# A change to a kernel

A Trainium2 kernel in raw Bass. Each change is traced through the code before it is run; then its result is given, and at the end why.

## The inputs

From the reference program:

~~~python
D_MODEL = 1024
BATCH = 1
SEQ = 512
DEPTH = 1
DEC_BATCH = 8
DEC_SEQ = 1
PAST_LEN = 4096
PAGE_SIZE = 128
A_WIDTH = D_MODEL
A_GROUPS = 8
A_GROUP_DIM = A_WIDTH // A_GROUPS
A_CHUNK = 128
B_DK = 128
B_DV = 128
B_HEADS = D_MODEL // B_DV
B_QK = B_HEADS * B_DK
B_V = B_HEADS * B_DV
C_QKV = 2 * B_QK + B_V
B_CONV = 4
B_CHUNK = 64
N_MEM = 256
M_HEADS = 4
M_HEAD_DIM = D_MODEL // M_HEADS
M_Q = M_HEADS * M_HEAD_DIM
N_GROUPS = 4
EXP_PER_GROUP = 8
N_EXPERTS = N_GROUPS * EXP_PER_GROUP
TOP_K = 2
D_EXPERT = 512
EPS = 1e-6
PROJ_SIZES = (A_WIDTH, A_WIDTH, C_QKV, B_V, B_HEADS, B_HEADS, M_Q, 3 * D_MODEL)
PROJ_WIDTH = 2 * A_WIDTH + C_QKV + B_V + 2 * B_HEADS + M_Q + 3 * D_MODEL
kernel_name = 'hybrid_gmlp_gdn_memxattn_hiermoe_step'
F32 = jnp.float32
~~~

The reference program's inputs, by name, type and shape:

~~~text
x_prompt: float32 [1, 512, 1024]
x_sample: float32 [8, 1, 1024]
mem_prompt: float32 [1, 256, 1024]
cache_mem_k: float32 [1, 8, 256, 4, 256]
cache_mem_v: float32 [1, 8, 256, 4, 256]
state_gdn: float32 [1, 8, 8, 128, 128]
state_conv: float32 [1, 8, 3, 3072]
norm_mix: float32 [1, 1024]
w_in: float32 [1, 1024, 10256]
b_gate: float32 [1, 3072]
w_s: float32 [1, 8, 128, 128]
b_s: float32 [1, 8, 128]
norm_a_v: float32 [1, 1024]
w_conv: float32 [1, 4, 3072]
a_log: float32 [1, 8]
dt_bias: float32 [1, 8]
norm_gdn_out: float32 [1, 128]
norm_mem: float32 [1, 1024]
w_mem_kv: float32 [1, 1024, 2048]
w_o: float32 [1, 1024, 1024]
norm_ffn: float32 [1, 1024]
w_router_group: float32 [1, 1024, 4]
b_router_group: float32 [1, 4]
w_router_expert: float32 [1, 1024, 32]
b_router_expert: float32 [1, 32]
w_exp_gate: float32 [1, 4, 8, 1024, 512]
w_exp_up: float32 [1, 4, 8, 1024, 512]
w_exp_down: float32 [1, 4, 8, 512, 1024]
norm_final: float32 [1024]
~~~

## The kernel

This version passes the check below. Parts that the changes do not touch are left out, as marked.

~~~python
from contextlib import ExitStack
import numpy as np
import concourse.bass as bass
from concourse import mybir
F32 = mybir.dt.float32
F32R = mybir.dt.float32r
BF16 = mybir.dt.bfloat16
I32 = mybir.dt.int32
ALU = mybir.AluOpType
ACT = mybir.ActivationFunctionType
AX = mybir.AxisListType
D = 1024
SEQ = 512
NS = 8
T = SEQ + NS
HALF = T // 2
KD = D // 128
NM = 256
NH = 8
MH = 4
CH = 128
NCH = SEQ // CH
BLK = 256
NG, EPG = 4, 8
NE = NG * EPG
DE = 512
CAP = 64
TT, NT = 104, 5
EPS = 1e-6
NPAIR = NE // 2
SC = 2 * KD
BLOCKS = [("av", 4), ("au", 4), ("mk", 4), ("mv", 4), ("ga", 4), ("qm", 4), ("gb", 4), ("z", 4),
          ("gc", 4), ("qkv", 12), ("wo", 4)]
BLOCK_KIND = [name for name, n in BLOCKS for _ in range(n)]
FIRST_BLOCK = {name: BLOCK_KIND.index(name) for name, _ in BLOCKS}
NBLK = len(BLOCK_KIND)
WO_BLOCK = FIRST_BLOCK["wo"]
WO_TILE = 2 * WO_BLOCK
# ... lines 39 to 79 left out
def make_schedule():
    after = {}
# ... lines 82 to 106 left out
    out = [("x_sumsq",)]
    for j in range(WO_TILE):
        out.append(("tile", j))
# ... lines 110 to 120 stand in the diff
for _e in SCHEDULE:
    _k = {"s_score": ("s_score",), "s_value": ("s_value",), "l2_sum": ("l2_sum",)}.get(_e[0], _e)
    if _e[0] in ("x_sumsq", "m_sumsq", "a_sumsq", "a_turn", "a_mix", "ba", "cumsum", "s_score", "s_cols",
                 "s_value", "s_back", "l2_sum", "l2_spread", "l2_s", "p_score", "p_turn", "p_value", "sd_bcast", "sd_state", "sd_ktok",
                 "sd_utok", "sd_outer") and _k not in SIDE:
        SIDE[_k] = len(SIDE)
NO_SIDE_MM = (("s_score",), ("s_value",), ("l2_sum",))
SIDE_MM = {_e: 1 + sum(SIDE[_f] < SIDE[_e] and _f not in NO_SIDE_MM for _f in SIDE) for _e in SIDE}
# ... lines 129 to 133 left out
def build_step(nc, a, o):
    ctx = ExitStack()
    with ctx:
        def sem(name):
            return ctx.enter_context(nc.semaphore(name))
# ... lines 139 to 141 left out
        at = 0
# ... lines 143 to 148 left out
        def place(name, shape, region, off=0, dt=F32):
            return nc.alloc_sbuf_tensor_at(name, shape, dt, offset=base + 4 * (words[region] + off))
# ... lines 151 to 159 left out
        rstd = fixed("rstd", [128, T])
# ... lines 161 to 181 left out
        def param(name, i=None, n=1):
            x, y = PARAM[name]
            return params[:, x:y] if i is None else params[:, x + i:x + i + n]
        x_in = place("x_in", [128, KD, T], "RA")
        x_sq = place("x_sq", [128, KD, T], "RA", 8 * T)
# ... lines 187 to 201 left out
        mem_h = place("mem_h", [128, KD, NM], "M", 0, F32R)
        mem_l = place("mem_l", [128, KD, NM], "M", 2048, F32R)
# ... lines 204 to 208 left out
        h2 = place("h2", [128, KD, T], "ZG")
        ht_h = place("ht_h", [128, KD, T], "HT", 0, F32R)
        ht_l = place("ht_l", [128, KD, T], "HT", 8 * T, F32R)
        dl = [[place(f"dl{h}_{n}", [128, 4, 128], "HT", (11 * h + n) * 512) for n in range(11)]
              for h in range(2)]
        h2p = [place(f"h2p{i}", [TT, NT, D], "HT", i * NT * D // 2, BF16) for i in range(3)]
        h2r = [place(f"h2r{i}", [TT, D], "HT", 3 * NT * D // 2 + i * D) for i in range(2)]
        y_hi = place("y_hi", [128, D], "HT", 3 * NT * D // 2 + 2 * D, F32R)
        y_lo = place("y_lo", [128, D], "HT", 3 * NT * D // 2 + 3 * D, F32R)
        mem = place("mem", [128, KD, NM], "CQ")
# ... lines 219 to 227 left out
        mk = place("mk", [128, KD, NM], "MKV")
# ... lines 229 to 237 left out
        w_r_h = place("w_r_h", [128, KD, NG + NE], "MKV", 288, F32R)
        w_r_l = place("w_r_l", [128, KD, NG + NE], "MKV", 576, F32R)
        raw = [place(f"raw{i}", [128, KD, BLK], "RAW", 2048 * i) for i in range(2)]
        w_h = [place(f"w_h{i}", [128, KD, BLK], "SPL", 4096 * i, F32R) for i in range(2)]
        w_l = [place(f"w_l{i}", [128, KD, BLK], "SPL", 4096 * i + 2048, F32R) for i in range(2)]
        k_tok = place("k_tok", [NS, NH, 128], "RAW")
# ... lines 244 to 249 stand in the diff
        e_down = [place("e_down0", [128, DE // 128, D], "RA", 8192), place("e_down1", [128, DE // 128, D], "RAW", 8192)]
        moe_at = [0]
# ... lines 252 to 268 left out
        rank = moe_buf("rank", [TT, NT, NE + 2])
# ... lines 270 to 286 left out
        fill = moe_z("fill", [1, 8])
        pp = [ctx.enter_context(nc.psum_tensor(f"pp{i}", [128, 2, 512], F32)) for i in range(4)]
        side = pp[3]
# ... lines 290 to 296 stand in the diff
        psum_free = [sem(f"psum_free{i}") for i in range(3)]
        tile_act = sem("tile_act")
        sq_ready, rstd_ready = sem("sq_ready"), sem("rstd_ready")
        h_norm, h_hi, h_lo = sem("h_norm"), sem("h_hi"), sem("h_lo")
        side_mm, side_free = sem("side_mm"), sem("side_free")
# ... lines 302 to 329 left out
        x1_ready = sem("x1_ready")
        router_mm, ht_mm, ht_hi, ht_lo = sem("router_mm"), sem("ht_mm"), sem("ht_hi"), sem("ht_lo")
# ... lines 332 to 334 left out
        ed_loaded = [sem(f"ed_loaded{i}") for i in range(2)]
        sc_free = sem("sc_free")
        sel_ready, pair_w_ready, gather_mm, xt_ready = (sem(n) for n in ("sel_ready", "pair_w_ready",
                                                                         "gather_mm", "xt_ready"))
        slot_w_ready, y_hi_ready = sem("slot_w_ready"), sem("y_hi_ready")
# ... lines 340 to 346 stand in the diff
        act_chain = sem("act_chain")
        QKV_DONE = 2 * NBLK
# ... lines 349 to 357 left out
        def out_of_psum(eng, j):
            eng.wait_ge(psum_free[j % 3], j // 3 + 1)
        @block.sync
        def _(sp):
# ... lines 362 to 366 left out
            def load_kv(n):
                if n >= 4:
                    sp.wait_ge(kv_used, n - 3)
                src = a["cache_k"][n] if n < NS else a["cache_v"][n - NS]
                sp.dma_start(kv_ring[:, n % 4, :], src).then_inc(kv_loaded[n % 4], 16)
            def pair(w, e, n):
                return a[w][bass.ds(e, n)].rearrange("o p (k n) -> p o k n", o=n, n=DE if w != "w_down" else D)
            def load_pair(e, used=None):
# ... lines 375 to 392 stand in the diff
            sp.dma_start(ws_t[:], a["ws_t"].rearrange("p (k n) -> p k n", k=NH)).then_inc(ws_loaded, 16)
            sp.dma_start(bs_row[:], a["bs"].rearrange("p (k n) -> p k n", k=NH)).then_inc(ws_loaded, 16)
            for ev in SCHEDULE:
                if ev[0] == "tile":
# ... lines 397 to 404 left out
                    if j == 31:
                        for i in range(29, 32):
                            out_of_psum(sp, i)
                        sp.dma_start(o["mk"].rearrange("p (k n) -> p k n", k=KD), mk[:]).then_inc(out_mem, 16)
# ... lines 409 to 417 left out
                    if j == QKV_TILE - 1:
                        sp.wait_ge(side_free, SIDE[("p_value", MH - 1)] + 1)
# ... lines 420 to 459 left out
            rounds = sp.value_load(n_rounds[0:1, 0:1], min_val=1, max_val=9)
# ... lines 461 to 474 left out
        def _(pe):
            mm = nc.tensor.matmul
            def begin(ev):
                n = SIDE[ev]
                if n:
                    pe.wait_ge(side_free, n)
# ... lines 481 to 488 left out
            def tile(j):
# ... lines 490 to 495 left out
                if j >= WO_TILE + 3:
                    pe.wait_ge(x1_ready, j - WO_TILE - 2)
# ... lines 498 to 504 stand in the diff
                    for k in range(KD):
                        for m_, w_ in ((mem_h, w_h), (mem_h, w_l), (mem_l, w_h)):
                            last = mm(ps[:, 0, 0:BLK], m_[:, k, ms], w_[s][:, k, :],
                                      start=(n == 0), stop=(n == 3 * KD - 1))
                            n += 1
                    last.then_inc(tile_mm, 1)
                    return
                cs = slice(i * 128, (i + 1) * 128)
                if what == "mk":
                    moving = [(ps[:, 0, 0:NM], slice(0, NM))]
                    xh, xl = mem_h, mem_l
                else:
# ... lines 517 to 522 stand in the diff
                                      start=(k == 0 and q == 0), stop=(k == KD - 1 and q == 2))
                last.then_inc(tile_mm, 1)
            def delta(c):
# ... lines 526 to 534 left out
                def four(hh, out, lhs, rhs):
                    for u in range(4):
                        last = mm(out[:, u, :], lhs(4 * hh + u, u), rhs(4 * hh + u, u), start=True, stop=True)
                    return last
# ... lines 539 to 576 left out
                if c == 0:
                    pe.wait_ge(side_free, len(SIDE))
                    for i in range(3):
                        pe.wait_ge(psum_free[i], WO_TILE // 3)
# ... lines 581 to 588 left out
                for l in range(6):
                    def m_t(hh):
# ... lines 591 to 594 left out
                        return four(hh, bank[hh][2], lambda h, u: dl[hh][1][:, u, :],
                                    lambda h, u: dl[hh][2][:, u, :])
                    def t_x(hh):
# ... lines 598 to 605 stand in the diff
                    each(f"tx{l}", t_x)
                def wk(hh):
                    wd(hh, "tu5")
                    wa(hh, "vb")
                    return four(hh, bank[hh][3], lambda h, u: dl[hh][5][:, u, :],
                                lambda h, u: dl[hh][3][:, u, :])
# ... lines 612 to 662 left out
            def experts(n, j):
# ... lines 664 to 687 left out
                for t in range(NT):
                    one = sel[j][:, t, :, :].rearrange("p a n -> p (a n)")
                    dst = pp[2][:, 0, t * TT:(t + 1) * TT] if t < 4 else pp[2][:, 1, 0:TT]
# ... lines 691 to 710 left out
            for ev in SCHEDULE:
# ... lines 712 to 801 left out
                elif e == "p_score":
                    begin(ev)
                    h = ev[1]
                    for c in range(NCH):
                        dst = side[:, c // 2, (c % 2) * NM:(c % 2 + 1) * NM]
# ... lines 807 to 864 left out
                elif e in ("sd_ktok", "sd_utok"):
                    begin(ev)
                    if e == "sd_utok":
                        pe.wait_ge(sd_u, 1)
                    for h in range(NH):
                        src = s_u[:, h, :] if e == "sd_utok" else qkv[:, NH + h, SEQ:T]
                        last = nc.tensor.transpose(side[0:NS, h // 4, (h % 4) * 128:(h % 4 + 1) * 128], src,
# ... lines 872 to 883 stand in the diff
                    delta(ev[1])
                elif e == "o_sum":
                    for hh in range(2):
                        pe.wait_ge(delta_dve[hh], dve_at(hh, NCH - 1, "s"))
                    for h in range(NH):
                        pe.wait_ge(on_sq, h + 1)
                        for hf in range(2):
                            last = mm(pp[0][0:16, hf, 0:HALF], const("pick")[:, 15 - h:31 - h],
# ... lines 892 to 902 left out
                elif e == "f_sumsq":
                    pe.wait_ge(x1_ready, 8)
                    sum_rows(pp[3], h2, sq_ready, 16, T).then_inc(fin_mm, 1)
                elif e == "router":
                    pe.wait_ge(wr_split, 1)
                    pe.wait_ge(h_lo, 32)
                    for t in range(NT):
# ... lines 910 to 922 stand in the diff
                            last = nc.tensor.transpose(
                                pp[1 + t % 3][0:TT, k // 4, (k % 4) * 128:(k % 4 + 1) * 128],
                                h2[:, k, t * TT:(t + 1) * TT], const("ident"))
                        last.then_inc(ht_mm, 1)
                elif e == "rank":
# ... lines 928 to 937 left out
                elif e == "moe":
                    pe.wait_ge(ht_lo, NT)
                    pe.wait_ge(rounds_set, 1)
                    rounds = pe.value_load(n_rounds[0:1, 0:1], min_val=1, max_val=9)
# ... lines 942 to 946 left out
                    pe.wait_ge(y_out, rounds * NPAIR + 1)
# ... lines 948 to 951 left out
        def _(act):
# ... lines 953 to 958 left out
            def split_hi(b):
                act.wait_ge(raw_loaded[b % 2], 16 * (b // 2 + 1))
                if b >= 2:
                    act.wait_ge(tile_mm, 2 * (b - 1))
                fn(w_h[b % 2][:], raw[b % 2][:], ACT.Copy).then_inc(hi_ready, 1)
            def squares(dst, src, done):
                for k in range(KD):
# ... lines 966 to 971 stand in the diff
                what, t = kind(j)
                b = j // 2
                if j % 2 == 0 and b + 1 < (WO_BLOCK if b < WO_BLOCK else NBLK) and b + 1 != WO_BLOCK + 1:
# ... lines 975 to 978 left out
                if what in ("av", "au"):
                    act.wait_ge(tile_mm, j + 1)
                    dst = av if what == "av" else au
                    fn(whole(dst[:, t, :]), ps, ACT.Gelu_apprx_tanh).then_inc(psum_free[j % 3], 1)
                elif what in ("ga", "gc"):
                    act.wait_ge(tile_mm, j + 1)
                    fn(ps, ps, ACT.Sigmoid, bias=param("b_gate", t + (16 if what == "gc" else 0)))\
                        .then_inc(tile_act, 1)
                elif what == "gb":
                    act.wait_ge(tile_mm, j + 1)
                    fn(whole(zg[:, t, :]), ps, ACT.Sigmoid, bias=param("b_gate", t + 8))\
                        .then_inc(psum_free[j % 3], 1)
                elif what == "z":
                    act.wait_ge(tile_mm, j + 1)
                    fn(ps, ps, ACT.Silu).then_inc(tile_act, 1)
                elif what == "qkv":
                    act.wait_ge(tile_mm, j + 1)
# ... lines 996 to 1001 left out
                    fn(whole(xpad[t % 2][:, 3:3 + T]), ps, ACT.Copy).then_inc(conv_copy, 1)
                    if t >= 2:
                        act.wait_ge(conv_silu, t - 1)
                    fn(whole(cacc[t % 2][:, :]), ps, ACT.Copy, scale=param("w_conv", 4 * t + 3))\
                        .then_inc(psum_free[j % 3], 1)
# ... lines 1007 to 1020 stand in the diff
                    for k in range(KD):
                        act.wait_ge(h_norm, k + 1)
                        fn(ht_h[:, k, :], x_in[:, k, :], ACT.Copy).then_inc(h_hi, 1)
                elif e == "m_sumsq":
                    act.wait_ge(mem_loaded, 16)
                    squares(mem_sq, mem, sq_ready)
                    act.wait_ge(side_mm, SIDE_MM[ev])
                    root_mean(side, D, NM).then_inc(side_free, 1)
                    for k in range(KD):
                        act.wait_ge(h_norm, 8 + k + 1)
                        fn(mem_h[:, k, :], mem[:, k, :], ACT.Copy).then_inc(h_hi, 1)
                elif e == "a_sumsq":
                    act.wait_ge(side_mm, SIDE_MM[ev])
                    root_mean(side, D, T).then_inc(side_free, 1)
                elif e == "a_turn":
                    act.wait_ge(side_mm, SIDE_MM[ev])
                    fn(av_tok[:, ev[1], :].rearrange("p (a n) -> p a n", a=2), side[:], ACT.Copy)\
                        .then_inc(side_free, 1)
                elif e == "ba":
                    act.wait_ge(wba_loaded, 16)
                    fn(w_ba_h[:], w_ba[:], ACT.Copy).then_inc(wba_hi, 1)
# ... lines 1042 to 1095 left out
                elif e == "delta":
# ... lines 1097 to 1117 left out
                    for hh in range(2):
                        wp(hh, "turn_u")
                        fn(dl[hh][2][:], bank[hh][2], ACT.Copy).then_inc(delta_act[hh], 1)
                    for hh in range(2):
                        wp(hh, "wk")
                        fn(dl[hh][9][:], bank[hh][3], ACT.Copy, scale=-1.0).then_inc(delta_act[hh], 1)
                    for hh in range(2):
                        wp(hh, "uu")
                        fn(dl[hh][10][:], bank[hh][0], ACT.Copy).then_inc(delta_act[hh], 1)
                elif e == "o_sum":
                    for hh in range(2):
                        act.wait_ge(delta_dve[hh], dve_at(hh, NCH - 1, "s"))
                        act.wait_ge(delta_pe[hh], pe_at(hh, NCH - 1, "ss"))
                    act.wait_ge(sd_o, 1)
                    for h in range(NH):
                        if h >= 4:
                            act.wait_ge(on_mm, h - 3)
                        fn(osq[h % 4][:], qkv[:, h, :], ACT.Square).then_inc(on_sq, 1)
                    act.wait_ge(on_mm, NH)
# ... lines 1137 to 1146 stand in the diff
                    act.wait_ge(wr_loaded, 16)
                    fn(w_r_h[:], w_r[:], ACT.Copy).then_inc(wr_hi, 1)
                elif e == "f_sumsq":
                    for k in range(KD):
                        act.wait_ge(x1_ready, k + 1)
                        fn(h2[:, k, :], x1[:, k, :], ACT.Square).then_inc(sq_ready, 1)
                    act.wait_ge(fin_mm, 1)
# ... lines 1154 to 1172 stand in the diff
                    def tokens(n):
                        act.wait_ge(gather_mm, n + 1)
                        fn(xt[:].rearrange("p (a k) n -> p a (k n)", a=2), pp[0][:], ACT.Copy).then_inc(xt_ready, 1)
                    tokens(0)
                    with act.Fori(0, rounds) as r:
                        with act.Fori(0, NPAIR // 2) as p:
                            for j in range(2):
                                n = (r * (NPAIR // 2) + p) * 2 + j
# ... lines 1181 to 1184 left out
                                fn(sel_t[j][:, 4 * TT:T], pp[2][:, 1, 0:TT], ACT.Copy).then_inc(selt_out, 1)
                                tokens(n + 1)
                                act.wait_ge(at_mm, n + 1)
                                fn(act_t[:].rearrange("p a n -> p (a n)"), pp[1][:, 0, :], ACT.Copy)\
                                    .then_inc(at_out, 1)
                                act.wait_ge(slot_w_ready, n + 1)
                                for hf in range(2):
                                    act.wait_ge(y_mm, n * 2 + hf + 1)
                                    fn(y_hi[:, hf * 512:(hf + 1) * 512], pp[2][:, hf, :], ACT.Copy,
# ... lines 1194 to 1200 stand in the diff
        @block.gpsimd
        def _(pool):
            tt = nc.gpsimd.tensor_tensor
            pool.wait_ge(const_in, 32)
            for ev in SCHEDULE:
# ... lines 1206 to 1232 left out
                elif e == "x_sumsq":
                    pool.wait_ge(ws_loaded, 32)
                    tt(ws_t[:], ws_t[:], const("triu").rearrange("p (o n) -> p o n", o=1)
                       .to_broadcast([128, NH, CH]), ALU.mult).then_inc(ws_masked, 1)
                elif e == "ba":
                    pool.wait_ge(wba_hi, 1)
                    tt(w_ba_l[:], w_ba[:], w_ba_h[:].bitcast(F32), ALU.subtract).then_inc(wba_split, 1)
                elif e == "sd_outer":
                    h = ev[1]
                    if h == 0:
                        pool.wait_ge(side_free, SIDE[("sd_state",)] + 1)
                    tt(s0[:, h, :, :], s0[:, h, :, :], s_bc[:, 1, :, h:h + 1].to_broadcast([128, NS, 128]),
                       ALU.mult).then_inc(sd_dec, 1)
                elif e == "m_split":
                    pool.wait_ge(wr_hi, 1)
                    tt(w_r_l[:], w_r[:], w_r_h[:].bitcast(F32), ALU.subtract).then_inc(wr_split, 1)
        @block.vector
        def _(dve):
            tt = nc.vector.tensor_tensor
            ts_ = nc.vector.tensor_scalar
            stt = nc.vector.scalar_tensor_tensor
# ... lines 1254 to 1259 left out
            def weights_lo(b):
                dve.wait_ge(hi_ready, b + 1)
                tt(w_l[b % 2][:], raw[b % 2][:], w_h[b % 2][:].bitcast(F32), ALU.subtract).then_inc(lo_ready, 1)
            def normed(dst, src, gain, n, done):
# ... lines 1264 to 1269 stand in the diff
                    tt(lo[:, k, :], src[:, k, :], hi[:, k, :].bitcast(F32), ALU.subtract).then_inc(h_lo, 1)
            def tile(j):
                what, t = kind(j)
                b = j // 2
                if j % 2 == 0 and b + 1 < (WO_BLOCK if b < WO_BLOCK else NBLK) and b + 1 != WO_BLOCK + 1:
                    weights_lo(b + 1)
                ps = pp[j % 3][:, :, 0:HALF]
                free = psum_free[j % 3]
                def whole(x):
                    return x.rearrange("p (a n) -> p a n", a=2)
                if what in ("mk", "mv", "qm", "wo"):
                    dve.wait_ge(tile_mm, j + 1)
                if what == "mk":
                    copy(mk[:, t, :], pp[j % 3][:, 0, 0:NM]).then_inc(free, 1)
# ... lines 1284 to 1295 left out
                elif what == "gc":
                    dve.wait_ge(tile_act, 16 + t + 1)
                    dve.wait_ge(side_free, SIDE[("p_value", t // 2)] + 1)
                    tt(whole(qc[:, t, :]), ps, whole(qc[:, t, :]), ALU.mult).then_inc(free, 1)
                elif what == "qkv":
                    out_of_psum(dve, j)
                    c_, x_ = cacc[t % 2], xpad[t % 2]
# ... lines 1303 to 1309 left out
                elif what == "wo":
                    dve.wait_ge(xres_loaded, 16)
                    tt(whole(x1[:, t, :]), ps, whole(x_res[:, t, :]), ALU.add).then_inc(x1_ready, 1)
            dve.wait_ge(const_in, 32)
            for ev in SCHEDULE:
                e = ev[0]
# ... lines 1316 to 1329 stand in the diff
                elif e == "a_mix":
                    g = ev[1]
                    if g == 0:
# ... lines 1333 to 1335 left out
                        link(tt(s_tmp[:], av[:, :, SEQ:T],
                                param("ws00").rearrange("p (g o) -> p g o", o=1).to_broadcast([128, NH, NS]), ALU.mult))
# ... lines 1338 to 1341 left out
                    tt(au[:, g:g + 2, 0:SEQ], side[:], au[:, g:g + 2, 0:SEQ], ALU.mult).then_inc(side_free, 1)
                elif e == "ba":
                    dve.wait_ge(side_mm, SIDE_MM[ev])
                    copy(ba[:, 0:4, :].rearrange("p c n -> p (c n)"), side[:, 0, 0:64])
                    copy(ba[0:NS, 4, :], side[0:NS, 0, 64:80]).then_inc(side_free, 1)
                    dve.wait_ge(side_free, SIDE[ev] + 1)
# ... lines 1348 to 1428 left out
                elif e == "sd_bcast":
# ... lines 1430 to 1438 left out
                    copy(s_qk[:].rearrange("p h b -> p (h b)"), side[:, 1, 0:NS * NH]).then_inc(side_free, 1)
                elif e == "sd_state":
                    dve.wait_ge(side_free, SIDE[("sd_bcast",)] + 1)
# ... lines 1442 to 1450 left out
                    tt(qkv[:, 0:NH, SEQ:T], s_qk[:], s_tmp[:], ALU.add).then_inc(side_free, 1)
                elif e == "sd_utok":
                    dve.wait_ge(side_mm, SIDE_MM[ev])
                    copy(u_tok[:].rearrange("p h n -> p (h n)").rearrange("p (a n) -> p a n", a=2), side[0:NS])\
                        .then_inc(side_free, 1)
                elif e == "sd_outer":
                    h = ev[1]
                    def diag(h):
                        if h >= 2:
                            dve.wait_ge(side_mm, SIDE_MM[("sd_outer", h - 2)])
                        tt(u_diag[h % 2][:], u_tok[:, h:h + 1, :].to_broadcast([NS, NS, 128]),
                           const("ident", NS)[:, 0:NS].rearrange("p (c o) -> p c o", o=1)
                           .to_broadcast([NS, NS, 128]), ALU.mult).then_inc(sd_diag, 1)
                    if h == 0:
                        dve.wait_ge(side_free, SIDE[("sd_utok",)] + 1)
                        diag(0)
                    if h + 1 < NH:
# ... lines 1468 to 1474 stand in the diff
                    if h == 0:
                        nc.vector.memset(small[:, 0, 1:2], 0.0).then_inc(sd_o, 1)
                elif e == "delta":
# ... lines 1478 to 1494 left out
                    for hh in range(2):
# ... lines 1496 to 1498 left out
                        tt(dl[hh][1][:], bank[hh][1], dl[hh][1][:], ALU.mult).then_inc(delta_dve[hh], 1)
                    for hh in range(2):
                        wp(hh, "kk")
                        dve.wait_ge(delta_dve[hh], dve_at(hh, c, "bs"))
                        tt(dl[hh][1][:], bank[hh][2], dl[hh][1][:], ALU.mult).then_inc(delta_dve[hh], 1)
# ... lines 1504 to 1508 left out
                    for hh in range(2):
                        link(tt(dl[hh][0][:], dl[hh][0][:], wide(const("triu")), ALU.mult))
                        wp(hh, "kq")
                        tt(dl[hh][0][:], bank[hh][3], dl[hh][0][:], ALU.mult).then_inc(delta_dve[hh], 1)
                    for hh in range(2):
                        wa(hh, "eg")
                        tt(dl[hh][8][:], qkv[:, 4 * hh:4 * hh + 4, cs], dl[hh][8][:], ALU.mult)\
                            .then_inc(delta_dve[hh], 1)
                    for l in range(6):
                        x, y = CONST["merge"]
                        mask = consts[:, x + l * 128:x + (l + 1) * 128]
                        for hh in range(2):
                            wp(hh, f"mt{l}")
# ... lines 1522 to 1528 stand in the diff
                        copy(qkv[:, 4 * hh:4 * hh + 4, cs], bank[hh][1]).then_inc(delta_dve[hh], 1)
                    for hh in range(2):
                        wp(hh, "ss")
# ... lines 1532 to 1540 left out
                elif e == "o_sum":
                    for hh in range(2):
                        dve.wait_ge(delta_dve[hh], dve_at(hh, NCH - 1, "s"))
                    for h in range(NH):
                        tt(zg[:, h, :], qkv[:, h, :], zg[:, h, :], ALU.mult).then_inc(on_z, 1)
                elif e == "o_spread":
# ... lines 1547 to 1554 left out
                    z = zg[:, h, :].rearrange("p (a n) -> p a n", a=2)
                    tt(z, pp[1 + h % 3][:, :, 0:HALF], z, ALU.mult).then_inc(on_mul, 1)
                    if h:
# ... lines 1558 to 1571 stand in the diff
                            param("b_router")[0:TT].rearrange("p (o n) -> p o n", o=1)
                            .to_broadcast([TT, NT, NG + NE]), ALU.add))
                    gl = lg[:, :, 0:NG]
# ... lines 1575 to 1594 left out
                    tt(r8[:, :, 4:8, 1], gl, wide(g_top, 4), ALU.subtract).then_inc(lg_ready, 1)
# ... lines 1596 to 1607 left out
                    def over_groups(x):
                        return x[:].rearrange("p t (o x) -> p t o x", o=1).to_broadcast([TT, NT, NG, EPG])
                    link(tt(comb[:].rearrange("p t (g x) -> p t g x", g=NG), over_groups(w8), o4, ALU.mult))
# ... lines 1611 to 1622 stand in the diff
                             hit[:], ALU.add, ALU.mult))
                    link(ts_(rank[:, :, 0:NE], rank[:, :, 0:NE], -1.0, None, ALU.add))
                    link(ts_(rank[:, :, NE:NE + 2], rank[:, :, 0:2], -float(CAP), None, ALU.add))
                    link(nc.vector.tensor_reduce(cnt[:, 0:1], pp[0][:, 1, 160:160 + NE], AX.X, ALU.max))
                    link(ts_(cnt[:, 8:16], const("rounds"), cnt[:, 0:1], None, ALU.is_lt))
# ... lines 1628 to 1635 left out
                    nc.vector.memset(fill[:, 0:1], 0.0).then_inc(sc_free, 2)
                elif e == "moe":
                    dve.wait_ge(rounds_set, 1)
                    dve.wait_ge(ht_mm, NT)
                    rounds = dve.value_load(n_rounds[0:1, 0:1], min_val=1, max_val=9)
# ... lines 1641 to 1648 left out
                    def add_back(n, s0_, s1_):
                        for s in range(s0_, s1_):
                            dc, hf = s // 2, s % 2
                            dve.wait_ge(sc_mm, n * SC + s + 1)
                            xs = x1[:, dc, hf * HALF:(hf + 1) * HALF]
                            tt(xs, pp[3][:, s % 2, 0:HALF], xs, ALU.add).then_inc(sc_free, 1)
                    one_hot(0, 0, 0)
                    with dve.Fori(0, rounds) as r:
                        with dve.Fori(0, NPAIR // 2) as p:
                            for j in range(2):
# ... lines 1659 to 1675 left out
                                for hf in range(2):
                                    dve.wait_ge(y_hi_ready, n * 2 + hf + 1)
                                    cs = slice(hf * 512, (hf + 1) * 512)
                                    last = stt(y_lo[:, cs], pp[2][:, hf, :], slot_w[:, 0:1], y_hi[:, cs].bitcast(F32),
                                               ALU.mult, ALU.subtract)
                                last.then_inc(y_out, 1)
                        dve.wait_ge(sel_ready, (r + 1) * NPAIR + 1)
                        ts_(rank[:], rank[:], -float(CAP), None, ALU.add).then_inc(rank_moved, 1)
# ... lines 1684 to 1691 stand in the diff
    import numpy as _np
    import concourse.bacc as _bacc
    from concourse.bass_utils import run_bass_kernel_spmd as _run
# ... lines 1695 to 1755 left out
~~~

## The check

Each version is built for the chip and then run in the instruction-level simulator with its race detector on. The run must end, and the outputs must be finite and agree with the reference within bounds. A version can fail by a data race, a semaphore race, a deadlock, NaN or inf, wrong values, a read of memory that it has not written, or a refusal by the build. The simulator fills memory that was never written with NaN and refuses most reads of bytes that still belong to an earlier tile. The race detector takes semaphore waits and drains, with what follows from them, as order. Queue order serves between TensorE's matmuls and transposes, except in the row-tile case below; on another engine it does not order a compute instruction's write after an earlier compute instruction's read, whatever the distance. It also counts as data races, when nothing orders them, two engines on one PSUM bank and 32-partition quadrant, reads included; two matmuls from different row tiles of one tiling mode into one bank and quadrant; and two Pool instructions in which different Q7 cores both read or both write the same 16 partitions, the cores being counted from each operand's start partition. A wait on an engine's compute instruction covers its earlier compute instructions. Most reads of SBUF or PSUM bytes last written under another tensor's name are refused, padding included.

## Change 1, to the kernel above

~~~diff
--- before.py
+++ after.py
@@ -110,11 +110,11 @@
         out += after.get(j, [])
     out += [("conv_s",), ("l2_spread", 6), ("l2_spread", 7), ("l2_s",)]
     out += [("sd_bcast",), ("sd_state",), ("sd_ktok",), ("sd_utok",)] + [("sd_outer", h) for h in range(NH)]
-    out += [("delta", c) for c in range(NCH)]
+    out += [("delta", 0), ("wo_split",)] + [("delta", c) for c in range(1, NCH)]
     out += [("o_sum",)] + [("o_spread", h) for h in range(NH)]
     out += [("m_split",)]
     out += [("tile", j) for j in range(WO_TILE, 2 * NBLK)]
-    out += [("f_sumsq",), ("router",), ("h_turn",), ("rank",), ("moe",), ("final",)]
+    out += [("f_sumsq",), ("h_turn", 0, 3), ("router",), ("h_turn", 3, NT), ("rank",), ("moe",), ("final",)]
     return out
 SCHEDULE = make_schedule()
 SIDE = {}
@@ -244,6 +244,8 @@
         u_tok = place("u_tok", [NS, NH, 128], "RAW", 1024)
         u_diag = [place(f"u_diag{i}", [NS, NS, 128], "RAW", 2048 + 1024 * i) for i in range(2)]
         s0 = place("s0", [128, NH, NS, 128], "SPL")
+        hr_h = place("hr_h", [128, KD, T], "RAW", 0, F32R)
+        hr_l = place("hr_l", [128, KD, T], "RAW", KD * T, F32R)
         fsq = place("fsq", [128, KD, T], "RA")
         e_gate = place("e_gate", [128, 2, KD, DE], "RA")
         e_up = place("e_up", [128, 2, KD, DE], "RAW")
@@ -290,7 +292,8 @@
         bank = [[pp[2 * h + i // 2][:, i % 2, :].rearrange("p (u n) -> p u n", u=4) for i in range(4)]
                 for h in range(2)]
         const_in = sem("const_in")
-        x_loaded, mem_loaded, ws_loaded = sem("x_loaded"), sem("mem_loaded"), sem("ws_loaded")
+        x_loaded = [sem(f"x_loaded{i}") for i in range(2)]
+        mem_loaded, ws_loaded = sem("mem_loaded"), sem("ws_loaded")
         raw_loaded = [sem(f"raw_loaded{i}") for i in range(2)]
         hi_ready, lo_ready = sem("w_hi_ready"), sem("w_lo_ready")
         tile_mm = sem("tile_mm")
@@ -340,7 +343,7 @@
         gate_mm, gu_mm, silu_done, act_ready = (sem(n) for n in ("gate_mm", "up_mm", "silu_done", "act_ready"))
         at_mm, at_out, y_mm, y_out = (sem(n) for n in ("act_turned_mm", "act_turned_out", "y_mm", "y_out"))
         selt_mm, selt_out, sc_mm = (sem(n) for n in ("sel_turned_mm", "sel_turned_out", "sc_mm"))
-        ht_part = sem("ht_part")
+        ht_part, ht_mid = sem("ht_part"), sem("ht_mid")
         fin_mm, fin_sq, fin_done, rank_moved = (sem(n) for n in (
             "fin_mm", "fin_sq", "fin_done", "rank_moved"))
         dve_chain = sem("dve_chain")
@@ -375,18 +378,21 @@
                 if used is not None:
                     sp.wait_ge(gate_mm, used)
                 sp.dma_start(e_gate[:], pair("w_gate", e, 2)).then_inc(eg_loaded, 16)
-                if used is not None:
+                if used is None:
+                    sp.dma_start(e_down[0][:], pair("w_down", e, 1)[:, 0]).then_inc(ed_loaded[0], 16)
+                    sp.wait_ge(router_mm, 1)
+                else:
                     sp.wait_ge(gu_mm, used)
-                else:
-                    sp.wait_ge(tile_mm, 2 * NBLK)
                 sp.dma_start(e_up[:], pair("w_up", e, 2)).then_inc(eu_loaded, 16)
                 if used is not None:
                     sp.wait_ge(y_mm, 2 * used)
-                for i in range(2):
-                    sp.dma_start(e_down[i][:], pair("w_down", e + i, 1)[:, 0]).then_inc(ed_loaded[i], 16)
+                    sp.dma_start(e_down[0][:], pair("w_down", e, 1)[:, 0]).then_inc(ed_loaded[0], 16)
+                sp.dma_start(e_down[1][:], pair("w_down", e + 1, 1)[:, 0]).then_inc(ed_loaded[1], 16)
+            xk = a["x_t"].rearrange("p (k n) -> p k n", k=KD)
+            for i in range(2):
+                sp.dma_start(x_in[:, 4 * i:4 * i + 4, :], xk[:, 4 * i:4 * i + 4, :]).then_inc(x_loaded[i], 16)
             sp.dma_start(consts[:], a["consts"]).then_inc(const_in, 16)
             sp.dma_start(params[:], a["params"]).then_inc(const_in, 16)
-            sp.dma_start(x_in[:], a["x_t"].rearrange("p (k n) -> p k n", k=KD)).then_inc(x_loaded, 16)
             sp.dma_start(mem[:], a["mem_t"].rearrange("p (k n) -> p k n", k=KD)).then_inc(mem_loaded, 16)
             load_block(0)
             load_block(1)
@@ -498,7 +504,9 @@
                 elif j >= 3 and j < WO_TILE:
                     pe.wait_ge(psum_free[j % 3], j // 3)
                 need = {"mk": 16, "mv": 16, "wo": 24}.get(what, 8)
-                pe.wait_ge(h_lo, need)
+                first = j in (0, 2 * FIRST_BLOCK["mk"], WO_TILE)
+                if not first:
+                    pe.wait_ge(h_lo, need)
                 if what == "mv":
                     ms = slice(i * 128, (i + 1) * 128)
                     n = 0
@@ -517,6 +525,8 @@
                     moving = [(ps[:, hf, 0:HALF], slice(hf * HALF, (hf + 1) * HALF)) for hf in range(2)]
                     xh, xl = ht_h, ht_l
                 for k in range(KD):
+                    if first:
+                        pe.wait_ge(h_lo, need - KD + k + 1)
                     for q, (w_, x_) in enumerate(((w_h, xh), (w_h, xl), (w_l, xh))):
                         for dst, ts in moving:
                             last = mm(dst, w_[s][:, k, cs], x_[:, k, ts],
@@ -598,8 +608,9 @@
                         wd(hh, f"x{l}")
                         if l == 0:
                             wd(hh, "at")
-                        four(hh, bank[hh][3], lambda h, u: dl[hh][3][:, u, :],
-                             lambda h, u: dl[hh][4][:, u, :])
+                        if l < 5:
+                            four(hh, bank[hh][3], lambda h, u: dl[hh][3][:, u, :],
+                                 lambda h, u: dl[hh][4][:, u, :])
                         return four(hh, bank[hh][2], lambda h, u: dl[hh][4][:, u, :],
                                     lambda h, u: dl[hh][3][:, u, :])
                     each(f"mt{l}", m_t)
@@ -872,12 +883,17 @@
                                                    const("ident"))
                     last.then_inc(side_mm, 1)
                 elif e == "sd_outer":
-                    begin(ev)
                     h = ev[1]
+                    if h == 0:
+                        begin(ev)
+                    elif h == 1:
+                        pe.wait_ge(psum_free[2], WO_TILE // 3)
+                    else:
+                        pe.wait_ge(side_free, SIDE[ev] - 1)
                     pe.wait_ge(sd_diag, h + 1)
                     pe.wait_ge(side_free, SIDE[("sd_ktok",)] + 1)
                     for i in range(2):
-                        last = mm(side[:, i, :], k_tok[:, h, :], u_diag[h % 2][:, 4 * i:4 * i + 4, :],
+                        last = mm(pp[3 - h % 2][:, i, :], k_tok[:, h, :], u_diag[h % 2][:, 4 * i:4 * i + 4, :],
                                   start=True, stop=True)
                     last.then_inc(side_mm, 1)
                 elif e == "delta":
@@ -910,13 +926,14 @@
                         n = 0
                         ts = slice(t * TT, (t + 1) * TT)
                         for k in range(KD):
-                            for x_, w_ in ((ht_h, w_r_h), (ht_h, w_r_l), (ht_l, w_r_h)):
+                            for x_, w_ in ((hr_h, w_r_h), (hr_h, w_r_l), (hr_l, w_r_h)):
                                 last = mm(pp[0][0:TT, 0, t * 36:(t + 1) * 36], x_[:, k, ts], w_[:, k, :],
                                           start=(n == 0), stop=(n == 3 * KD - 1))
                                 n += 1
                     last.then_inc(router_mm, 1)
                 elif e == "h_turn":
-                    for t in range(NT):
+                    pe.wait_ge(h_norm, 24)
+                    for t in range(ev[1], ev[2]):
                         if t >= 3:
                             pe.wait_ge(ht_lo, t - 2)
                         for k in range(KD):
@@ -966,6 +983,7 @@
                     fn(dst[:, k, :], src[:, k, :], ACT.Square).then_inc(done, 1)
             def root_mean(ps, n, w):
                 dst = rstd[:, 0:w].rearrange("p (a n) -> p a n", a=2)
+                nc.scalar.preload_act_table_set("natural_log_exp_and_others")
                 link(fn(dst, ps[:, :, 0:w // 2], ACT.Ln, bias=const("eps"), scale=1.0 / n))
                 return fn(rstd[:, 0:w], rstd[:, 0:w], ACT.Exp, scale=-0.5)
             def tile(j):
@@ -1007,14 +1025,16 @@
                     if t >= 1:
                         act.wait_ge(conv_sum, t)
                         fn(qkv[:, t - 1, 0:SEQ], cacc[(t - 1) % 2][:, 0:SEQ], ACT.Silu).then_inc(conv_silu, 1)
-            act.wait_ge(const_in, 32)
             for ev in SCHEDULE:
                 e = ev[0]
                 if e == "tile":
                     tile(ev[1])
                 elif e == "x_sumsq":
-                    act.wait_ge(x_loaded, 16)
-                    squares(x_sq, x_in, sq_ready)
+                    for k in range(KD):
+                        if k % 4 == 0:
+                            act.wait_ge(x_loaded[k // 4], 16)
+                        fn(x_sq[:, k, :], x_in[:, k, :], ACT.Square).then_inc(sq_ready, 1)
+                    act.wait_ge(const_in, 32)
                     split_hi(0)
                     act.wait_ge(side_mm, SIDE_MM[ev])
                     root_mean(side, D, T).then_inc(side_free, 1)
@@ -1137,10 +1157,11 @@
                     link(fn(orn[:].rearrange("p (a n) -> p a n", a=2), pp[0][0:16, :, 0:HALF], ACT.Ln,
                             bias=const("eps", 16), scale=1.0 / 128))
                     fn(orn[:], orn[:], ACT.Exp, scale=-0.5).then_inc(on_rows, 1)
-                elif e == "m_split":
+                elif e == "wo_split":
                     act.wait_ge(out_s0, 16)
                     split_hi(WO_BLOCK)
                     split_hi(WO_BLOCK + 1)
+                elif e == "m_split":
                     for k in range(KD):
                         act.wait_ge(on_done, k + 1)
                         fn(ht_h[:, k, :], mrg[:, k, :], ACT.Copy).then_inc(h_hi, 1)
@@ -1154,19 +1175,22 @@
                     root_mean(pp[3], D, T).then_inc(rstd_ready, 1)
                     for k in range(KD):
                         act.wait_ge(h_norm, 16 + k + 1)
-                        fn(ht_h[:, k, :], h2[:, k, :], ACT.Copy).then_inc(h_hi, 1)
+                        fn(hr_h[:, k, :], h2[:, k, :], ACT.Copy).then_inc(h_hi, 1)
                 elif e == "router":
                     act.wait_ge(lg_ready, 1)
                     link(fn(r8[:, :, 4:8, 0], r8[:, :, 4:8, 1], ACT.Exp))
                     fn(r8[:, :, 0:1, 3], r8[:, :, 0:1, 2], ACT.Exp).then_inc(lg_exp, 1)
                 elif e == "h_turn":
-                    act.wait_ge(router_mm, 1)
-                    for t in range(NT):
+                    def middle(t):
+                        act.wait_ge(ht_part, t + 1)
+                        fn(h2p[1][:, t, :], h2r[t % 2][:], ACT.Copy).then_inc(ht_mid, 1)
+                    for t in range(ev[1], ev[2]):
                         act.wait_ge(ht_mm, t + 1)
                         fn(h2p[0][:, t, :].rearrange("p (a n) -> p a n", a=2), pp[1 + t % 3][0:TT], ACT.Copy)\
                             .then_inc(ht_hi, 1)
-                        act.wait_ge(ht_part, t + 1)
-                        fn(h2p[1][:, t, :], h2r[t % 2][:], ACT.Copy).then_inc(ht_hi, 1)
+                        if t > ev[1]:
+                            middle(t - 1)
+                    middle(ev[2] - 1)
                 elif e == "moe":
                     act.wait_ge(rounds_set, 1)
                     rounds = act.value_load(n_rounds[0:1, 0:1], min_val=1, max_val=9)
@@ -1194,7 +1218,7 @@
                                        scale=slot_w[:, 0:1]).then_inc(y_hi_ready, 1)
                 elif e == "final":
                     for k in range(KD):
-                        act.wait_ge(x1_ready, 8 + k + 1)
+                        act.wait_ge(sc_free, rounds * (NPAIR * SC) + 2 + 2 * (k + 1))
                         fn(fsq[:, k, :], x1[:, k, :], ACT.Square).then_inc(fin_sq, 1)
                     act.wait_ge(fin_mm, 2)
                     root_mean(pp[0], D, T).then_inc(rstd_ready, 1)
@@ -1264,6 +1288,15 @@
                 for k in range(KD):
                     stt(dst[:, k, :], src[:, k, :], param(gain, k), rstd[:, 0:n], ALU.mult, ALU.mult)\
                         .then_inc(done, 1)
+            def normed_split(dst, src, gain, n, done, lo, hi, at):
+                for k in range(KD + 1):
+                    if k < KD:
+                        stt(dst[:, k, :], src[:, k, :], param(gain, k), rstd[:, 0:n], ALU.mult, ALU.mult)\
+                            .then_inc(done, 1)
+                    if k:
+                        dve.wait_ge(h_hi, at + k)
+                        tt(lo[:, k - 1, :], dst[:, k - 1, :], hi[:, k - 1, :].bitcast(F32), ALU.subtract)\
+                            .then_inc(h_lo, 1)
             def split_lo(lo, hi, src, at):
                 for k in range(KD):
                     dve.wait_ge(h_hi, at + k + 1)
@@ -1316,14 +1349,12 @@
                 if e == "tile":
                     tile(ev[1])
                 elif e == "x_sumsq":
+                    weights_lo(0)
                     dve.wait_ge(side_free, SIDE[ev] + 1)
-                    weights_lo(0)
-                    normed(x_in, x_in, "norm_mix", T, h_norm)
-                    split_lo(ht_l, ht_h, x_in, 0)
+                    normed_split(x_in, x_in, "norm_mix", T, h_norm, ht_l, ht_h, 0)
                 elif e == "m_sumsq":
                     dve.wait_ge(side_free, SIDE[ev] + 1)
-                    normed(mem, mem, "norm_mem", NM, h_norm)
-                    split_lo(mem_l, mem_h, mem, 8)
+                    normed_split(mem, mem, "norm_mem", NM, h_norm, mem_l, mem_h, 8)
                 elif e == "a_sumsq":
                     dve.wait_ge(side_free, SIDE[ev] + 1)
                     normed(av, av, "norm_a_v", T, a_normed)
@@ -1468,7 +1499,7 @@
                         diag(h + 1)
                     dve.wait_ge(side_mm, SIDE_MM[ev])
                     dve.wait_ge(sd_dec, h + 1)
-                    tt(s0[:, h, :, :].rearrange("p (a b) n -> p a (b n)", a=2), side[:],
+                    tt(s0[:, h, :, :].rearrange("p (a b) n -> p a (b n)", a=2), pp[3 - h % 2][:],
                        s0[:, h, :, :].rearrange("p (a b) n -> p a (b n)", a=2), ALU.add).then_inc(side_free, 1)
                     dve.wait_ge(side_free, SIDE[ev] + 1)
                     nc.vector.memset(small[:, 0, 0:1], 0.0).then_inc(sd_new, 1)
@@ -1522,7 +1553,8 @@
                             tt(dl[hh][4][:], bank[hh][2], wide(mask), ALU.mult).then_inc(delta_dve[hh], 1)
                         for hh in range(2):
                             wp(hh, f"tx{l}")
-                            tt(dl[hh][2][:], dl[hh][2][:], bank[hh][3], ALU.subtract)
+                            if l < 5:
+                                tt(dl[hh][2][:], dl[hh][2][:], bank[hh][3], ALU.subtract)
                             tt(dl[hh][3][:], dl[hh][3][:], bank[hh][2], ALU.subtract).then_inc(delta_dve[hh], 1)
                     for hh in range(2):
                         wp(hh, "oo")
@@ -1558,14 +1590,15 @@
                         merge(h - 1)
                     if h == NH - 1:
                         merge(h)
-                elif e == "m_split":
+                elif e == "wo_split":
                     weights_lo(WO_BLOCK)
                     weights_lo(WO_BLOCK + 1)
+                elif e == "m_split":
                     split_lo(ht_l, ht_h, mrg, 16)
                 elif e == "f_sumsq":
                     dve.wait_ge(rstd_ready, 1)
                     normed(h2, x1, "norm_ffn", T, h_norm)
-                    split_lo(ht_l, ht_h, h2, 24)
+                    split_lo(hr_l, hr_h, h2, 24)
                 elif e == "router":
                     dve.wait_ge(router_mm, 1)
                     link(tt(lg[:], pp[0][0:TT, 0, 0:180].rearrange("p (t n) -> p t n", t=NT),
@@ -1611,12 +1644,16 @@
                     tt(hit[:].rearrange("p t (g x) -> p t g x", g=NG), over_groups(ing), o4, ALU.mult)\
                         .then_inc(hit_ready, 1)
                 elif e == "h_turn":
-                    for t in range(NT):
-                        dve.wait_ge(ht_hi, 2 * t + 1)
+                    def low(t):
+                        dve.wait_ge(ht_mid, t + 1)
+                        tt(h2p[2][:, t, :], h2r[t % 2][:], h2p[1][:, t, :], ALU.subtract).then_inc(ht_lo, 1)
+                    for t in range(ev[1], ev[2]):
+                        dve.wait_ge(ht_hi, t + 1)
                         tt(h2r[t % 2][:].rearrange("p (a n) -> p a n", a=2), pp[1 + t % 3][0:TT],
                            h2p[0][:, t, :].rearrange("p (a n) -> p a n", a=2), ALU.subtract).then_inc(ht_part, 1)
-                        dve.wait_ge(ht_hi, 2 * t + 2)
-                        tt(h2p[2][:, t, :], h2r[t % 2][:], h2p[1][:, t, :], ALU.subtract).then_inc(ht_lo, 1)
+                        if t > ev[1]:
+                            low(t - 1)
+                    low(ev[2] - 1)
                 elif e == "rank":
                     dve.wait_ge(rank_mm, 1)
                     link(stt(rank[:, :, 0:NE], pp[0][0:TT, 1, 0:NT * NE].rearrange("p (t n) -> p t n", t=NT), 1.0,
@@ -1684,8 +1721,6 @@
                         dve.wait_ge(rank_moved, r + 1)
                     add_back(rounds * NPAIR, 0, SC)
                 elif e == "final":
-                    dve.wait_ge(sc_free, rounds * (NPAIR * SC) + 2 + SC)
-                    nc.vector.memset(fill[:, 0:1], 0.0).then_inc(x1_ready, 8)
                     dve.wait_ge(rstd_ready, 2)
                     normed(x1, x1, "norm_final", T, fin_done)
 def kernel(**inputs):
~~~

### Trace

**1. Inventory.**
- Schedule: `wo_split` after delta 0; `h_turn` split into tiles 0..2 before `router` and 3..4 after.
- `hr_h`, `hr_l` in RAW, words 0..4160 and 4160..8320.
- `x_loaded` becomes two semaphores; `ht_mid` is new.
- SP `load_pair`: `e_down0` earlier, `e_up` and `e_down1` behind `router_mm`; x loaded in halves.
- PE tile: `h_lo` waited for per k in the three first tiles.
- PE delta: the `bank[hh][3]` product is dropped at l=5, and its DVE subtraction too.
- `sd_outer`: alternates pp[3] and pp[2].
- Router operands move to hr; `h_turn` on PE gains `h_norm` 24.
- ACT: table preload, const wait moved, `wo_split`, `middle(t)`, final waits on `sc_free`.
- DVE: `normed_split`, `weights_lo(0)` first, `wo_split`, `low(t)`, the final memset removed.

**2. wo_split counts.** The block counts give WO_BLOCK = 9*4+12 = 48, WO_TILE = 96, NBLK = 52. `split_hi(48)` needs tile_mm 94 and `split_hi(49)` needs 96; both are reached before delta. SPL words 0..8192 hold `s0`, and `act.wait_ge(out_s0, 16)` covers its store. DVE then waits `hi_ready` before delta 1. Could SP hold the store or the weight load behind a later delta? Those SP lines are left out, so this stays open.

**3. hr in RAW.** hr ends at word 8320, so it covers `e_up` (0..8192) and 128 words of `e_down1`. Could the expert loads overwrite it? In the first `load_pair`, `sp.wait_ge(router_mm, 1)` stands before both loads, and that increment is on the last matmul reading hr. The ACT writes to hr wait on `h_norm` 17..24, which DVE raises after its last read of raw. Closed. The earlier `e_down0` load goes to RA words 8192..12288; some other tenants of RA are left out.

**4. First tiles.** Tile 0 waits for h_lo 1..8, the mk first tile 9..16, tile 96 17..24. `normed_split` raises h_norm k+1, then waits h_hi at+k for the slice normalised one trip earlier. ACT needs only h_norm k+1 for slice k, so no cycle forms: at k=1 DVE has raised h_norm 2 and waits h_hi 1, which needs h_norm 1. At k=8 only the last subtraction remains.

**5. x halves.** ACT waits `x_loaded[0]` at k=0 and `x_loaded[1]` at k=4. Its const wait now precedes `root_mean`, the first printed use of `const("eps")`. PE's use of a constant for the first sum lies in left-out lines.

**6. sd_outer.** h=0 uses pp[3], h=1 uses pp[2] after psum_free[2] reaches 32, the end of the tiles before 96. h=2 waits side_free SIDE[ev]-1, which is SIDE[h=0]+1, the DVE add for h=0. The same holds for h=3..7. u_diag is guarded by side_mm of h-2, and delta by side_free len(SIDE). Bank reuse closes.

**7. Delta l=5.** At l=5 the only dropped result is the subtraction into dl[2]; dl[3] still subtracts bank 2. ACT rewrites dl[2] at `turn_u`, and the printed `wk` reads dl[5] and dl[3]. The increments stay on the remaining instructions, so the counts hold.

**8. h_turn banks.** The early transposes for t=0,1,2 write pp[1], pp[2], pp[3]. PE waited x1_ready 8 in `f_sumsq`, so the wo tiles are drained. pp[3] was read by ACT in `root_mean`; rstd_ready, then h_norm 24, orders that. For t=3 PE waits ht_lo 1, which follows part 0's read of pp[1]; t=4 waits ht_lo 2. Closed. HT writes over ht_h follow ht_mm, which covers PE's earlier wo matmuls.

**9. h2r ring on DVE.** `h2r[t % 2]` has two slots. DVE now issues, for the first group:
- part(0): waits ht_hi 1, writes h2r[0], ht_part 1.
- part(1): waits ht_hi 2, writes h2r[1], ht_part 2.
- low(0): waits ht_mid 1, reads h2r[0], ht_lo 1.
- part(2): waits ht_hi 3, writes h2r[0], ht_part 3.
- low(1), low(2).

Is low(0)'s read of h2r[0] ordered before part(2)'s write of h2r[0]? Only `dve.wait_ge(ht_hi, t + 1)` stands between them, with value 3. ACT's stream is hi(0), hi(1), middle(0), hi(2), middle(1), middle(2). Before hi(2), ACT has waited ht_mm 3 and, in middle(0), ht_part 1. ht_part 1 is part(0), before low(0) in DVE's queue, so it says nothing about low(0).

**10. Another route through PE?** ht_mm 3 comes from the transposes of t=2. `if t >= 3: pe.wait_ge(ht_lo, t - 2)` does not apply, so PE waited only h_norm 24 there. No path from ht_lo 1 to ht_hi 3 exists. The ACT read in middle(0) is covered, since low(0) waited ht_mid 1, but a wait on ACT does not prove that DVE's own low(0) has finished.

**11. Comparison with the old order.** Formerly part(2) waited ht_hi 5. ACT raised 5 only after waiting ht_part 2, which was part(1), and part(1) followed low(0) on DVE. That gave low(0) → part(1) → ACT → part(2). The new order puts low(0) after part(1) on DVE and hi(2) before middle(1) on ACT, so both links are gone.

**12. Does DVE's queue close it?** The check states that queue order off TensorE does not order a compute instruction's write after an earlier compute instruction's read, whatever the distance. The Trainium skill's VectorE page describes a drain between operations, but calls it a start-to-start gap and not a data-visibility fence. No explicit drain instruction is printed. The operands are SBUF bytes of one tensor, full [104, 1024] each, so the overlap is complete. The race stands.

**13. Second group.** part(3) writes h2r[1], last read by low(1). The DVE router steps lie between; `dve.wait_ge(lg_exp, ...)` style lines are left out, but `lg_ready` goes to ACT and PE from later DVE instructions. This needs no verdict given step 9.

**14. Final.** sc_free starts at 2 and gains 16 per pair; ACT's wait for k adds 2(k+1), the two halves of slice k, giving 16 at k=7. This equals the old full wait. `rstd_ready` 2 then covers the DVE normalisation.

**15. Weighing.** The reuse of h2r[0] between low(0) and part(2) is unordered on every schedule, from printed lines alone. Before it in time stands only the open question of SP's order around `wo_split`, which could produce a hang but has no printed evidence. The forecast is a data race reported in `h_turn` at t=2.

Verdict before the run: it fails with a data race (chance of passing: 7 in 100).

### Result

The version failed with a data race.

~~~text
RaceCondition: Single-core race (core 0)
WRITE(h2r0_122) without proper synchronization with prior op READ(h2r0_122) which is DVE instruction #652, but this WRITE is only synchronized with DVE instructions through #650.
Prior Instruction I-10797 : DVE TensorTensor wait:S[ht_mid]>=1 out=[dt.bfloat16@h2p2_121_set:[[5120, 104], [1, 1024]]] in=[dt.float32@h2r0_122_set:[[1024, 104], [1, 1024]], dt.bfloat16@h2p1_120_set:[[5120, 104], [1, 1024]]] op=AluOpType.subtract  update:S[ht_lo]++1
Current Instruction I-10799 : DVE TensorTensor wait:S[ht_hi]>=3 out=[dt.float32@h2r0_122_set:[[1024, 104], [1, 1024]]] in=[dt.float32@pp3_set:[[1024, 104], [1, 1024]], dt.bfloat16@h2p0_119_set+2048:[[5120, 104], [1, 1024]]] op=AluOpType.subtract  update:S[ht_part]++1
~~~

## Trying a fix

Step 9 found this fault: instruction I-10799 is part(2), held only by ht_hi 3, and I-10797 is low(0), DVE #652, beyond the covered #650. A repair must supply completion of low(t-2) before part(t); ht_lo t-1 states exactly that, and also covers the second group.

~~~diff
--- before.py
+++ after.py
@@ -1650,4 +1650,6 @@
                     for t in range(ev[1], ev[2]):
                         dve.wait_ge(ht_hi, t + 1)
+                        if t >= 2:
+                            dve.wait_ge(ht_lo, t - 1)
                         tt(h2r[t % 2][:].rearrange("p (a n) -> p a n", a=2), pp[1 + t % 3][0:TT],
                            h2p[0][:, t, :].rearrange("p (a n) -> p a n", a=2), ALU.subtract).then_inc(ht_part, 1)
~~~

low(0) raises ht_lo 1 before part(2) is reached; part(3) and part(4) wait for 2 and 3, already issued too. Since low(t) itself waits for ht_mid, ACT's read of the slot is covered as well, and no cycle forms. No count changes. The risk is a later fault that the stop hid: a left-out line tied to the old ht_hi or x1_ready counts, or the expert loads into RA and RAW. That risk looks moderate. Chance of passing: 84 in 100.

The patched version passed the check.

The pass confirms that `ht_lo` supplies the missing order at t=2, where it cures the fault. At t=3 and t=4 printed lines already gave that order through `lg_ready`, so there the wait adds none. The split `h_turn` and the delayed `low(t)` stay; the patch gives up only the freedom of part(2) to start before low(0) completes. The patched version was not run on a chip.

## Why change 1 failed

The deciding rule is the check's: on an engine other than TensorE, queue order does not order a compute instruction's write after an earlier compute instruction's read, whatever the distance. Before the change the protection was a round trip through ACT, which waited for an increment that stood after the read in DVE's queue.

On a chip (not run) the outcome is unclear. The Trainium skill calls the VectorE queue strict FIFO and says the next operation waits for the pipe to empty, which makes harm unlikely. It also says that an operation that is not held starts earlier, and measures only reads after writes.

The trace in hindsight. The forecast was right. Steps 9 to 11 decided it, and their values hold when recounted.

Step 13 is unsupported in "`lg_ready` goes to ACT and PE": the only printed wait on it is ACT's, and some PE lines are left out. It also left closed ground open: `act.wait_ge(lg_ready, 1)` precedes hi(3), and that increment stands after low(2) on DVE, so part(3) and part(4) are ordered by printed lines.

Step 15 is false in "only": steps 3 and 5 had also left points open, the other tenants of RA and PE's use of a constant for the first sum. Steps 2, 3 and 5 rested partly on left-out lines. The patched version keeps those SP, RA and constant accesses, so its pass settles them for the simulator.

To carry over. When a ring's reader is moved later in the queue of an engine other than TensorE, and the same engine rewrites the slot, recheck that the slot's next write is ordered after its last read: by a wait, direct or through other engines, on an increment raised by that read or by a later compute instruction of that engine, or by a drain. A wait on another engine's increment may cover only an older instruction.
